# A change to a kernel

A Trainium2 kernel in Tile. Each change is traced through the code before it is run; then its result is given, and at the end why.

## The inputs

From the reference program:

~~~python
D_MODEL = 1024
BATCH = 1
SEQ = 1024
DEPTH = 2
N_A = DEPTH // 2
N_B = DEPTH - N_A
HEAD_DIM = 64
N_HEADS = D_MODEL // HEAD_DIM
N_META = 16
BLOCK = 128
PAD = BLOCK - N_META
D_DECAY_LORA = max(32, int(round(1.8 * D_MODEL ** 0.5 / 32)) * 32)
D_AAA_LORA = max(32, int(round(1.8 * D_MODEL ** 0.5 / 32)) * 32)
D_MV_LORA = max(32, int(round(1.3 * D_MODEL ** 0.5 / 32)) * 32)
D_GATE_LORA = max(32, int(round(0.6 * D_MODEL ** 0.8 / 32)) * 32)
D_FF = int(math.ceil(8 * D_MODEL / 3 / 256)) * 256
CONV_WIDTH = 3
GN_EPS = 64e-5
RMS_EPS = 1e-6
kernel_name = "yoco_rwkv7_stickbreaking_hybrid"
_drawn_inputs = setup_inputs
def setup_inputs(seed: int = 0) -> dict:
    key = jax.random.key(seed)
    ks = jax.random.split(key, 40)
    counter = iter(range(40))
    def nk():
        return ks[next(counter)]
    def nrm(shape, s):
        return jax.random.normal(nk(), shape, jnp.float32) * s
    def uni(shape, lo, hi):
        return jax.random.uniform(nk(), shape, jnp.float32, lo, hi)
    D, F2 = D_MODEL, 2 * D_FF
    nv = max(N_A - 1, 0)
    return {
        "x": nrm((BATCH, SEQ, D), 1.0),
        "meta_tokens": nrm((N_META, D), 1.0),
        "norm_mix_g": 1.0 + nrm((DEPTH, D), 0.02),
        "norm_ffn_g": 1.0 + nrm((DEPTH, D), 0.02),
        "ffn_up": nrm((DEPTH, D, F2), D ** -0.5),
        "ffn_conv_w": nrm((DEPTH, CONV_WIDTH, F2), CONV_WIDTH ** -0.5),
        "ffn_conv_b": nrm((DEPTH, F2), 0.01),
        "ffn_down": nrm((DEPTH, D_FF, D), D_FF ** -0.5),
        "rw_mix": uni((N_A, 6, D), 0.0, 1.0),
        "rw_wr": nrm((N_A, D, D), D ** -0.5),
        "rw_wk": nrm((N_A, D, D), D ** -0.5),
        "rw_wv": nrm((N_A, D, D), D ** -0.5),
        "rw_wo": nrm((N_A, D, D), D ** -0.5),
        "rw_w0": uni((N_A, D), -6.5, -1.0),
        "rw_w1": nrm((N_A, D, D_DECAY_LORA), D ** -0.5),
        "rw_w2": nrm((N_A, D_DECAY_LORA, D), 0.1 * D_DECAY_LORA ** -0.5),
        "rw_a0": nrm((N_A, D), 0.1),
        "rw_a1": nrm((N_A, D, D_AAA_LORA), D ** -0.5),
        "rw_a2": nrm((N_A, D_AAA_LORA, D), 0.1 * D_AAA_LORA ** -0.5),
        "rw_g1": nrm((N_A, D, D_GATE_LORA), D ** -0.5),
        "rw_g2": nrm((N_A, D_GATE_LORA, D), D_GATE_LORA ** -0.5),
        "rw_kk": 0.85 + nrm((N_A, D), 0.05),
        "rw_ka": 1.0 + nrm((N_A, D), 0.05),
        "rw_rk": nrm((N_A, N_HEADS, HEAD_DIM), 0.1),
        "rw_lnx_g": 1.0 + nrm((N_A, D), 0.02),
        "rw_lnx_b": nrm((N_A, D), 0.01),
        "rw_v0": 1.0 + nrm((nv, D), 0.1),
        "rw_v1": nrm((nv, D, D_MV_LORA), D ** -0.5),
        "rw_v2": nrm((nv, D_MV_LORA, D), 0.1 * D_MV_LORA ** -0.5),
        "kv_norm_g": 1.0 + nrm((D,), 0.02),
        "sb_wk": nrm((D, D), D ** -0.5),
        "sb_wv": nrm((D, D), D ** -0.5),
        "sb_wq": nrm((N_B, D, D), D ** -0.5),
        "sb_wo": nrm((N_B, D, D), D ** -0.5),
        "final_norm_g": 1.0 + nrm((D,), 0.02),
    }
def setup_inputs(seed=0):
    import zlib
    import numpy as np
    out = dict(_drawn_inputs(seed))
    spreads = {}
    factors = {'norm_ffn_g': 3.132,
     'ffn_conv_b': 6.061,
     'rw_w1': 8.0,
     'rw_w2': 8.0,
     'rw_lnx_g': 4.947,
     'rw_lnx_b': 8.0,
     'kv_norm_g': 16.108,
     'final_norm_g': 8.111}
    for name, (base, spread) in spreads.items():
        noise = np.random.default_rng([zlib.crc32(name.encode()), seed]).standard_normal(out[name].shape)
        drawn = base * np.exp(spread * noise) if base else spread * noise
        out[name] = __import__('jax').numpy.asarray(drawn.astype(out[name].dtype))
    for name, factor in factors.items():
        out[name] = (out[name] * factor).astype(out[name].dtype)
    return out
~~~

## The kernel

This version passes the check below. Parts that the changes do not touch are left out, as marked.

~~~python
# ... lines 1 to 4 stand in the diff
from concourse import mybir
from concourse.masks import make_identity
from concourse._compat import with_exitstack
F32 = mybir.dt.float32
F32R = mybir.dt.float32r
AF = mybir.ActivationFunctionType
ALU = mybir.AluOpType
PSUM = bass.MemoryType.PSUM
DRAM = bass.MemoryType.DRAM
P = 128
D = 1024
KT = 8
NMETA = 16
SEQ = 1024
L = NMETA + SEQ
NP = 8
FF = 2816
NF = FF // P
KAPPA = math.exp(-0.5)
GN_EPS = 64e-5
RMS_EPS = 1e-6
TT = 104
NT = L // TT
SEGS = [(0, 528), (528, 512)]
CHUNKS3 = [(0, 348), (348, 346), (694, 346)]
SEG_OFF = {0: 16, 1: 0}
class InOrder:
    def __init__(self, tc, eng):
        self.tc, self.eng = tc, eng
    def __getattr__(self, name):
        op = getattr(self.eng, name)
        return lambda *args, **kw: self.tc.keep_in_program_order(op(*args, **kw))
def halves(n):
    return [(0, n // 2), (n // 2, n // 2)]
@with_exitstack
def kernel_body(ctx: ExitStack, tc: tile.TileContext, a: dict, out: bass.AP):
    nc = tc.nc
    mm = nc.tensor.matmul
    V = nc.vector
    S = nc.scalar
    G = nc.gpsimd
    cp = ctx.enter_context(tc.tile_pool(name="cp", bufs=1))
    dr = ctx.enter_context(tc.tile_pool(name="dr", bufs=1, space=DRAM))
    MP = {"n": 0}
    WP = {}
    def mtile(shape, name, dt=F32R, i=None):
        if i is None:
            i = MP["n"] % 16
            MP["n"] += 1
        return MP["pool"].tile(shape, dt, tag=f"M{i}", bufs=1, name=name)
    def f(ap):
        return ap.bitcast(F32)
    def copy_act(o, i, scale=1.0):
        return S.activation(o, i, AF.Copy, scale=scale)
    @contextmanager
    def behind(*ins):
        with ExitStack() as e:
            for i in ins:
                e.enter_context(tc.issue_after(i.ins))
            yield
    ident = cp.tile([P, P], F32, name="ident")
    make_identity(nc, ident)
    ones = cp.tile([P, P], F32, name="ones")
    V.memset(ones, 1.0)
    rows = []
    base = {}
    def addp(name, ap2d, n):
        base[name] = sum(r[1] for r in rows)
        rows.append((ap2d, n))
    fl = {
        "norm_mix_g": (a["norm_mix_g"].rearrange("l (t p) -> (l t) p", p=P), 16),
        "mix": (a["rw_mix"].rearrange("o i (t p) -> (o i t) p", p=P), 48),
        "norm_ffn_g": (a["norm_ffn_g"].rearrange("l (t p) -> (l t) p", p=P), 16),
        "w0": (a["rw_w0"].rearrange("o (t p) -> (o t) p", p=P), 8),
        "a0": (a["rw_a0"].rearrange("o (t p) -> (o t) p", p=P), 8),
        "kk": (a["rw_kk"].rearrange("o (t p) -> (o t) p", p=P), 8),
        "ka": (a["rw_ka"].rearrange("o (t p) -> (o t) p", p=P), 8),
        "rk": (a["rw_rk"].rearrange("o (t h) d -> (o t) (h d)", h=2), 8),
        "lnx_g": (a["rw_lnx_g"].rearrange("o (t p) -> (o t) p", p=P), 8),
        "lnx_b": (a["rw_lnx_b"].rearrange("o (t p) -> (o t) p", p=P), 8),
# ... lines 85 to 119 left out
        wf = WP["pool"].tile([P, kt, m], F32, tag="wf", bufs=WP.get("wf", 2), name=f"wf_{name}")
# ... lines 121 to 125 left out
        wh = WP["pool"].tile([P, kt, m], F32R, tag="wh", name=f"wh_{name}")
        wl = WP["pool"].tile([P, kt, m], F32R, tag="wl", name=f"wl_{name}")
        copy_act(wh, wf)
        G.tensor_tensor(wl, wf, f(wh), op=ALU.subtract)
# ... lines 130 to 150 left out
    y_s = [[dr.tile([P, n], F32, name=f"y_s{i}{s}") for s, (_, n) in enumerate(SEGS)] for i in range(KT)]
    o_s = [dr.tile([P, L], F32, name=f"o_s{i}") for i in range(KT)]
    NS = 528
# ... lines 154 to 165 left out
    PC = kp.tile([P, 2, NP, NC], F32, name="PC")
    PC0 = kp.tile([P, NP], F32, name="PC0")
    def rwkv_project(ap, pa):
# ... lines 169 to 171 left out
        def pmm(*args, **kw):
            return tc.keep_in_program_order(mm(*args, **kw))
# ... lines 174 to 280 left out
        class Mixer:
            AHEAD = 6
            def __init__(self, s, jobs, hs=None):
                self.s, self.jobs, self.n = s, jobs, SEGS[s][1]
                self.t = -self.AHEAD
                self.st = [dict() for _ in jobs]
# ... lines 287 to 350 left out
        def lora_in(s, out):
# ... lines 352 to 357 left out
                nc.sync.dma_start(wf[:, :, 0:64], wview(a["rw_w1"][0], 0, 64))
                nc.sync.dma_start(wf[:, :, 64:128], wview(a["rw_a1"][0], 0, 64))
                W["wa"] = split_w(wf, P, f"wa{s}")
                wf = WP["pool"].tile([P, KT, P], F32, tag="wf", name=f"wf_g1{s}")
                nc.sync.dma_start(wf, wview(a["rw_g1"][0], 0, P))
                W["g"] = split_w(wf, P, f"g1{s}")
                wf = WP["pool"].tile([P, KT, 32], F32, tag="wf", name=f"wf_g1b{s}")
                nc.sync.dma_start(wf, wview(a["rw_g1"][0], P, 32))
                gh = ap.tile([P, KT, 32], F32R, tag="g1bh", name=f"g1bh{s}")
                gl = ap.tile([P, KT, 32], F32R, tag="g1bl", name=f"g1bl{s}")
                with behind(*begun) if s == 0 else nullcontext():
                    copy_act(gh, wf)
                    V.tensor_tensor(gl, wf, f(gh), op=ALU.subtract)
                W["gb"] = (gh, gl)
                fs = [ps_l] * 4 if len(hv) == 1 else [ps_l] * 4 + [ps_d] * 3 + [ps_n]
                for c0, cn in hv:
                    for nm in "wagb":
                        acc.setdefault(nm, []).append(fs.pop(0)(f"p{nm}{s}{c0}"))
            def add(nm, m, w, m0, X, kt):
                wh, wl = W[w]
                for h, (c0, cn) in enumerate(hv):
                    for j, (ww, xx) in enumerate(((wh, X[0]), (wh, X[1]), (wl, X[0]))):
                        pmm(
                            acc[nm][h][0:m, 0:cn], ww[:, kt, m0 : m0 + m], xx[:, c0 : c0 + cn],
                            start=kt == 0 and j == 0, stop=kt == KT - 1 and j == 2,
                        )
            def step(i, kt, X):
                if i == 1:
                    add("w", 64, "wa", 0, X, kt)
                elif i == 4:
                    add("a", 64, "wa", 64, X, kt)
                else:
                    add("g", P, "g", 0, X, kt)
                    add("b", 32, "gb", 0, X, kt)
            def finish():
                LW = ap.tile([P, 2, NS], F32R, tag="LW", name=f"LW{s}")
                GH = ap.tile([P, 2, NS], F32R, tag="GH", name=f"GH{s}")
                G3 = ap.tile([96, NS], F32R, tag="G3", name=f"G3{s}")
                tw, ta, tg, tb = (H(f"t{nm}{s}") for nm in "wagb")
                for h, (c0, cn) in enumerate(hv):
                    cs = slice(c0, c0 + cn)
                    S.activation(tw[0:64, cs], acc["w"][h][0:64, 0:cn], AF.Tanh)
                    copy_act(ta[0:64, cs], acc["a"][h][0:64, 0:cn])
                for h, (c0, cn) in enumerate(hv):
                    cs = slice(c0, c0 + cn)
                    S.activation(tg[:, cs], acc["g"][h][:, 0:cn], AF.Sigmoid)
                    S.activation(tb[0:32, cs], acc["b"][h][0:32, 0:cn], AF.Sigmoid)
                for j, t in enumerate((tw, ta)):
                    copy_act(LW[0:64, j, 0:n], t[0:64, 0:n])
                    V.tensor_tensor(LW[64:128, j, 0:n], t[0:64, 0:n], f(LW[0:64, j, 0:n]), op=ALU.subtract)
                copy_act(GH[:, 0, 0:n], tg[:, 0:n])
                V.tensor_tensor(GH[:, 1, 0:n], tg[:, 0:n], f(GH[:, 0, 0:n]), op=ALU.subtract)
                copy_act(G3[0:32, 0:n], tb[0:32, 0:n])
                copy_act(G3[64:96, 0:n], tb[0:32, 0:n])
                V.tensor_tensor(G3[32:64, 0:n], tb[0:32, 0:n], f(G3[0:32, 0:n]), op=ALU.subtract)
                out.update(LW=LW, GH=GH, G3=G3)
            return weights, step, finish
        def load_l2(p, s, cd):
            cs = slice(p * P, (p + 1) * P)
            l2 = ap.tile([P, 2, 2, P], F32, tag="l2r", bufs=1, name=f"l2_{p}{s}")
            for h in range(2):
                nc.sync.dma_start(l2[64 * h : 64 * h + 64, 0, 0, :], a["rw_w2"][0][:, cs])
                nc.sync.dma_start(l2[64 * h : 64 * h + 64, 0, 1, :], a["rw_a2"][0][:, cs])
            nc.sync.dma_start(l2[:, 1, 0, :], a["rw_g2"][0][0:128, cs])
            for h in range(3):
                nc.sync.dma_start(l2[32 * h : 32 * h + 32, 1, 1, :], a["rw_g2"][0][128:160, cs])
            l2h = ap.tile([P, 2, 2, P], F32R, tag="l2h", bufs=1, name=f"l2h_{p}{s}")
            l2l = ap.tile([P, 2, 2, P], F32R, tag="l2l", bufs=1, name=f"l2l_{p}{s}")
            copy_act(l2h[:, 0], l2[:, 0])
            V.tensor_tensor(l2l[:, 0], l2[:, 0], f(l2h[:, 0]), op=ALU.subtract)
            copy_act(l2h[:, 1, 0, :], l2[:, 1, 0, :])
            copy_act(l2h[0:96, 1, 1, :], l2[0:96, 1, 1, :])
            V.tensor_tensor(l2l[:, 1, 0, :], l2[:, 1, 0, :], f(l2h[:, 1, 0, :]), op=ALU.subtract)
            V.tensor_tensor(l2h[64:96, 1, 1, :], l2[64:96, 1, 1, :], f(l2h[64:96, 1, 1, :]), op=ALU.subtract)
            cd["l2"] = (l2h, l2l)
        def lora_wa(p, s, cd, lora):
            l2h, l2l = cd["l2"]
            LW = lora["LW"]
            for j, nm in enumerate("sa"):
                cd[nm] = H(f"{nm}{p}{s}")
# ... lines 438 to 444 stand in the diff
                    yield
        def lora_g(p, s, cd, lora):
            l2h, l2l = cd["l2"]
            GH, G3 = lora["GH"], lora["G3"]
            q, u = p // 2, p % 2
            n = SEGS[s][1]
            for nm in "gG":
                cd[nm] = H(f"{nm}{p}{s}")
            for c0, cn in cols(s):
                ps = ps_d(f"l2g{p}{s}{c0}")
                pmm(ps[:, 0:cn], l2h[:, 1, 0, :], GH[:, 0, c0 : c0 + cn], start=True, stop=False)
                pmm(ps[:, 0:cn], l2h[:, 1, 0, :], GH[:, 1, c0 : c0 + cn], start=False, stop=False)
                pmm(ps[:, 0:cn], l2l[:, 1, 0, :], GH[:, 0, c0 : c0 + cn], start=False, stop=False)
                pmm(ps[:, 0:cn], l2h[0:96, 1, 1, :], G3[:, c0 : c0 + cn], start=False, stop=True)
                copy_act(cd["g"][:, c0 : c0 + cn], ps[:, 0:cn])
                copy_act(cd["G"][:, c0 : c0 + cn], ps[:, 0:cn], scale=pc("lnx_g", p))
                yield
            nc.sync.dma_start(g_s[s][q][:, u, :], cd["G"][:, 0:n])
        def proj(p, s, cd, nm, X):
            cd[nm] = H(f"{nm}{p}{s}")
            wh, wl = cd["W" + nm]
            for c0, cn in cols(s):
                ps = ps_d(f"{nm}p{p}{s}{c0}")
                for k in range(KT):
                    xh, xl = X[k]
                    for j, (ww, xx) in enumerate(((wh, xh), (wh, xl), (wl, xh))):
                        pmm(
                            ps[:, 0:cn], ww[:, k, :], xx[:, c0 : c0 + cn],
                            start=k == 0 and j == 0, stop=k == KT - 1 and j == 2,
                        )
                    if len(cols(s)) == 1 and k == KT // 2 - 1:
                        yield
                copy_act(cd[nm][:, c0 : c0 + cn], ps[:, 0:cn])
                yield
        def prep(p, s, cd, nm):
            wn = "rw_w" + nm
            cd["W" + nm] = wprep(wview(a[wn][0], p * P, P), KT, P, f"{wn}{p}{s}")
        def stage_e(p, s, cd):
            o, n = SEGS[s]
            off = SEG_OFF[s]
            nm = f"{p}{s}"
            q, u = p // 2, p % 2
            sv, av, k, r, v, g = (cd[x] for x in "sakrvg")
            hv = cols(s)
            ps_e = ps_d if (s, p) == (0, NP - 1) else ps_l
            V.tensor_tensor_scan(
                sv[:, 0:n], scanm[:, 16 - off : 16 - off + n], sv[:, 0:n], 0.0, op0=ALU.mult, op1=ALU.add
            )
            sq = H(f"sq{nm}")
            S.activation(sq[:, 0:n], k[:, 0:n], AF.Square, scale=pc("kk", p))
            yield
            tn = 88 if n == 528 else 128
            nt = n // tn
            hw = n // 2
            ps = ps_n(f"hr_kk{nm}")
            for i in range(nt):
                pmm(ps[0:tn, 2 * i : 2 * i + 2], sq[:, i * tn : (i + 1) * tn], sel2, start=True, stop=True)
            rs = rsqrt_small(ps[0:tn, 0 : 2 * nt], tn, 2 * nt, 1.0, 0.0, 1e-24, f"kk{nm}")
            bcs = []
            for i in range(2):
                bc = ap.tile([P, nt // 2, 2, 64], F32, tag="bc", bufs=2, name=f"bc_kk{nm}{i}")
                V.tensor_copy(
                    bc[0:tn],
                    rs[:, i * nt : (i + 1) * nt].rearrange("p (i e) -> p i e", e=2).unsqueeze(3)
                    .broadcast_to([tn, nt // 2, 2, 64]),
                )
                bcs.append(bc)
            yield
            Pd = H(f"P{nm}")
            S.activation(Pd[:, 0:n], sv[:, 0:n], AF.Exp, scale=-KAPPA)
            iP = sv
            S.activation(iP[:, 0:n], sv[:, 0:n], AF.Exp, scale=KAPPA)
            yield
            kk = H(f"kk{nm}")
            for i in range(2):
                pr = ps_e(f"hp_kk{nm}{i}")
                for j in range(nt // 2):
                    pmm(
                        pr[:, j * tn : (j + 1) * tn], bcs[i][0:tn, j].rearrange("p e d -> p (e d)"),
                        ident[0:tn, 0:tn], start=True, stop=True,
                    )
                c0 = i * hw
                V.scalar_tensor_tensor(
                    kk[:, c0 : c0 + hw], k[:, c0 : c0 + hw], pc("kk", p), pr[:, 0:hw], op0=ALU.mult, op1=ALU.mult
                )
            yield
            V.tensor_scalar(sq[:, 0:n], av[:, 0:n], pc("ka", p), der[:, 48 + p : 49 + p], op0=ALU.mult, op1=ALU.add)
            G.tensor_tensor(k[:, 0:n], k[:, 0:n], sq[:, 0:n], op=ALU.mult)
            G.tensor_tensor(av[:, 0:n], kk[:, 0:n], av[:, 0:n], op=ALU.mult)
            rk = H(f"rk{nm}")
            V.scalar_tensor_tensor(rk[:, 0:n], r[:, 0:n], pc("rk", p), k[:, 0:n], op0=ALU.mult, op1=ALU.mult)
            w = 1024 + (64 if s == 0 else 0)
            BK = ap.tile([P, 1088], F32, tag="BK", bufs=1, name=f"BK{nm}")
            AR = ap.tile([P, 1088], F32, tag="AR", bufs=1, name=f"AR{nm}")
            sets = [(8, 64, off, 64, BK[:, 0:1024], AR[:, 0:1024], PC[:, s, p, :])]
            if s == 0:
                G.memset(BK[:, 1024:1088], 0.0)
                G.memset(AR[:, 1024:1088], 0.0)
                sets.append((1, 16, 0, 32, BK[:, 1024:1088], AR[:, 1024:1088], PC0[:, p : p + 1]))
            for nch, cl, o0, pad, tb, tr, pcs in sets:
                def dv(t, h, nch=nch, cl=cl):
                    return t.rearrange("p (c h t) -> p c h t", c=nch, h=2)[:, :, h, 0:cl]
                def sv3(t, nch=nch, cl=cl, o0=o0):
                    return t[:, o0 : o0 + nch * cl].rearrange("p (c t) -> p c t", t=cl)
                for e in range(2):
                    es = slice(64 * e, 64 * e + 64)
                    V.tensor_tensor(dv(tb, e)[es], sv3(av)[es], sv3(iP)[es], op=ALU.mult)
                    V.tensor_tensor(dv(tb, 1 - e)[es], sv3(k)[es], sv3(iP)[es], op=ALU.mult)
                G.tensor_tensor(dv(tr, 1), sv3(r), sv3(Pd), op=ALU.mult)
                V.scalar_tensor_tensor(
                    dv(tr, 0)[:, :, 1:cl], sv3(kk)[:, :, 1:cl], -1.0, sv3(Pd)[:, :, 0 : cl - 1], op0=ALU.mult, op1=ALU.mult
                )
                V.tensor_scalar(dv(tr, 0)[:, :, 0:1], sv3(kk)[:, :, 0:1], -1.0, None, op0=ALU.mult)
                V.tensor_copy(pcs.unsqueeze(2), sv3(Pd)[:, :, cl - 1 : cl])
            nc.sync.dma_start(BK_s[s][q][:, u, :], BK[:, 0:w])
            nc.sync.dma_start(AR_s[s][q][:, u, :], AR[:, 0:w])
            yield
            vc = H(f"vc{nm}")
            for c0, cn in hv:
                pm = ps_e(f"vm{nm}{c0}")
                pmm(pm[:, 0:cn], blkm, v[:, c0 : c0 + cn], start=True, stop=True)
                V.tensor_tensor(vc[:, c0 : c0 + cn], v[:, c0 : c0 + cn], pm[:, 0:cn], op=ALU.subtract)
            nc.sync.dma_start(vc_s[s][q][:, u, :], vc[:, 0:n])
            yield
            bv = sq
            for c0, cn in hv:
                pb = ps_e(f"bo{nm}{c0}")
                pmm(pb[:, 0:cn], blk, rk[:, c0 : c0 + cn], start=True, stop=True)
                V.tensor_tensor(bv[:, c0 : c0 + cn], pb[:, 0:cn], v[:, c0 : c0 + cn], op=ALU.mult)
# ... lines 574 to 586 stand in the diff
            for _ in lora_g(p, s, cd, lora):
                pass
            step()
            prep(p, s, cd, "v")
            for _ in proj(p, s, cd, "r", X["r"]):
                step()
                tick()
            nx = {}
            if p + 1 < NP:
                prep(p + 1, s, nx, "k")
                load_l2(p + 1, s, nx)
            for i, _ in enumerate(proj(p, s, cd, "v", X["v"])):
# ... lines 599 to 606 stand in the diff
                for got in mixer.finish(n):
                    if got:
                        X[got[0]].append(got[3])
                        yield
            with behind(*begun) if s == 0 else nullcontext():
                load_l2(0, s, cd)
            for i, _ in enumerate(mixes("k", 32)):
                if i == 1:
                    lora_finish()
            prep(0, s, cd, "k")
            prep(0, s, cd, "r")
            m = mixes("r", 40)
            for _ in proj(0, s, cd, "k", X["k"]):
                for _ in range(4):
                    next(m, None)
            for _ in m:
                pass
            prep(0, s, cd, "v")
            m = mixes("v", 48)
            for _ in proj(0, s, cd, "r", X["r"]):
                for _ in range(4):
                    next(m, None)
            for _ in m:
                pass
            nx = {}
            for _ in lora_wa(0, s, cd, lora):
                pass
            for _ in lora_g(0, s, cd, lora):
                pass
            prep(1, s, nx, "k")
            load_l2(1, s, nx)
            for _ in proj(0, s, cd, "v", X["v"]):
                pass
            return nx
        e = iter(())
        first = phase0()
        next(first)
        next(first)
        hn0 = next(first)
        begun = hn0.pop("first")
        mixer = Mixer(0, mix_jobs(), hn0)
        done = []
        for s in range(2):
            lora, X = {}, {nm: [] for nm in "krv"}
            weights, lora_step, lora_finish = lora_in(s, lora)
            weights()
            for got in done:
                lora_step(*got[1:])
            for got in mixer.finish(24):
                if got:
                    lora_step(*got[1:])
                    if got[1] == 5:
                        next(e, None)
                        if got[2] == 3:
                            next(first, None)
            for _ in e:
                pass
            cd = {}
            nx = first_pair(s, cd, mixer, lora, lora_finish, X)
            done = []
            if s == 0:
                mixer = Mixer(1, mix_jobs())
            def tick():
                for _ in range(2):
                    got = mixer.advance()
# ... lines 672 to 681 stand in the diff
        rp = late[0]
        def ps(tag, bufs):
            pb = (early if tag in "at" else late)[1]
            return lambda name: pb.tile([P, 512], F32, tag=tag, bufs=bufs, name=name)
        ps_a, ps_t, ps_n, ps_c, ps_d, ps_y = ps("a", 2), ps("t", 2), ps("n", 1), ps("c", 1), ps("d", 1), ps("y", 1)
        HP = 1500
        pin = tc.keep_in_program_order
        def pmm(*args, **kw):
            return tc.keep_in_program_order(mm(*args, **kw))
        def ptr(*args):
            return tc.keep_in_program_order(nc.tensor.transpose(*args))
        LQ = InOrder(tc, nc.sync)
        V = InOrder(tc, nc.vector)
        G = InOrder(tc, nc.gpsimd)
        size = dict(
            g=16, S=128, R=256, PS=128, y=1024, GB=1024, ysq=1024, XT=1024, Ar=2048, UV=2048, BKt=2048, KV=1024, AR=4096,
            BKa=1024, BKb=1024, Aa=2048, AT=2048, XL=512, prd=512, vc=1024, xx=512,
        )
        at_end = (
            "g0 g1 g2 S00 S01 S10 S11 S20 S21 S30 S31 R0 R1 PS0 PS1 y0 y1 GB ysq XT1 Ar1 UV1 BKt1 KV1 AR1"
        ).split()
        def place(tag, name):
            pool_ = late if tag in at_end else early
            return pool_[0].tile([P, size[tag.rstrip("0123")]], F32, tag=tag, bufs=1, name=name)
        XTs = [place(f"XT{i}", f"XTb{i}").rearrange("p (u c t) -> p u c t", u=2, c=NC) for i in range(2)]
        ARs = [place(f"AR{i}", f"ARz{i}").rearrange("p (u e x) -> p u e x", u=2, e=2) for i in range(3)]
        def clear(t, eng):
            eng.memset(t[64:128, :, 0, :], 0.0)
            G.memset(t[0:64, :, 1, :], 0.0)
        clear(ARs[0], V)
        Rs = [place(f"R{i}", f"Rz{i}").rearrange("p (u e d) -> p u e d", u=2, e=2) for i in range(2)]
        selw = rp.tile([P, 32], F32, name="selw")
        V.memset(selw, 0.0)
        V.tensor_copy(selw[:, 0:2], sel2)
        maskA = early[0].tile([P, 2, 64], F32, name="maskA")
        V.memset(maskA, 1.0)
        mask0 = early[0].tile([64, 2, 32], F32, name="mask0")
        V.memset(mask0, 1.0)
        for (mt, C) in ((maskA, 64), (mask0, 32)):
            for half in range(2):
                for col in range(2):
                    sl = mt[half * C : (half + 1) * C, col, :]
                    G.affine_select(
                        out=sl, in_=sl, compare_op=ALU.is_ge, fill=0.0,
                        base=-1 if col == 0 else 0, pattern=[[1, C]], channel_multiplier=-1,
                    )
        xinit = early[0].tile([P, 8, 2, 32], F32, name="xinit")
        V.memset(xinit, 1.0)
        for g in range(4):
            G.affine_select(
                out=xinit[32 * g : 32 * g + 32], in_=xinit[32 * g : 32 * g + 32], compare_op=ALU.is_equal, fill=0.0,
                base=g, pattern=[[4, 8], [0, 2], [-1, 32]], channel_multiplier=0,
            )
        state = {}
        def substitute(X, A, tmp, size, eng):
            for j in range(size - 1):
                ni = j // 4 + 1
                w = size - 1 - j
                if len(X.shape) == 4:
                    shp = [P, ni, 2, w]
                    aj = A[:, j : j + 1, :, j + 1 : size].broadcast_to(shp)
                    xj = X[:, 0:ni, :, j : j + 1].broadcast_to(shp)
                    tm = tmp[:, 0:ni, :, 0:w]
                    xo = X[:, 0:ni, :, j + 1 : size]
                else:
                    shp = [P, ni, w]
                    aj = A[:, j : j + 1, j + 1 : size].broadcast_to(shp)
                    xj = X[:, 0:ni, j : j + 1].broadcast_to(shp)
                    tm = tmp[:, 0:ni, 0:w]
                    xo = X[:, 0:ni, j + 1 : size]
                eng(j).tensor_tensor(tm, aj, xj, op=ALU.mult)
                yield
                eng(j).tensor_tensor(xo, xo, tm, op=ALU.add)
                yield
        later, evacs = [], []
        def flush(*lists, n=0):
            for x in lists or (evacs, later):
                while len(x) > n:
                    x.pop(0)()
        def norm_out(nm, y, nt, per, G1, B1, dst):
# ... lines 762 to 817 left out
        def first_chunk():
# ... lines 819 to 821 left out
            AR0, BK0 = (fa[:, j * 512 : j * 512 + 512].rearrange("p (n x) -> p n x", n=NP) for j in range(2))
            Aa0, Ar0 = (
                fa[0:64, j * 512 : j * 512 + 512].rearrange("p (n e x) -> p n e x", n=NP, e=2) for j in (2, 3)
            )
            vc0, g0, b0 = (fb[:, j * 128 : j * 128 + 128].rearrange("p (n x) -> p n x", n=NP) for j in range(3))
            y = fb[:, 384:512]
            AT0 = fb[:, 512:768].rearrange("p (j t) -> p j t", j=16)
            XT0 = fb[0:64, 768:1024].rearrange("p (n x) -> p n x", n=NP)
            KV0 = fg[0:64, 0:512].rearrange("p (n x) -> p n x", n=NP)
# ... lines 831 to 840 left out
            for e in range(2):
                rsl = slice(64 * e, 64 * e + 64)
                ps = ps_a(f"A0{e}")
                for p in range(NP):
                    pmm(ps[0:64, p * 64 : p * 64 + 64], BK0[rsl, p], AR0[rsl, p], start=True, stop=True)
                psv = ps[0:64].rearrange("p (c h t) -> p c h t", c=NP, h=2)
                for h, dst in ((0, Aa0), (1, Ar0)):
                    V.tensor_tensor(
                        dst[:, :, e, :], psv[:, :, h, :], mask0[:, h : h + 1, :].broadcast_to([64, NP, 32]), op=ALU.mult
                    )
            AD0 = dr.tile([2, NP, 16, 16], F32, name="AD0")
# ... lines 852 to 858 left out
            BKt0 = place("BKt1", "BKt0")[0:64, 0:1024].rearrange("p (n e x) -> p n e x", n=NP, e=2)
            UV0 = place("UV1", "UV0")[0:64, 0:1024].rearrange("p (n e x) -> p n e x", n=NP, e=2)
            G.memset(UV0, 0.0)
            for e in range(2):
                rsl = slice(64 * e, 64 * e + 64)
                ps = ps_t(f"bt0{e}")
                for p in range(NP):
                    ptr(ps[0:64, p * 64 : p * 64 + 64], BK0[rsl, p], ident[rsl, rsl])
                copy_act(BKt0[:, :, e, :], ps[0:64].rearrange("p (c x) -> p c x", c=NP))
            for p4 in range(0, NP, 4):
# ... lines 869 to 876 left out
            yield from substitute(XL0, AT0, pr0, 16, lambda j: G)
            G.memset(XT0, 0.0)
            XD0 = dr.tile([2, NP, 16, 16], F32, name="XD0")
# ... lines 880 to 886 left out
            for p in range(NP):
# ... lines 888 to 893 left out
            for p in range(NP):
# ... lines 895 to 897 left out
            pin(S.activation(UV0[0:32, :, 0, :], c2[0:32].rearrange("p (c d) -> p c d", c=NP), AF.Copy))
            copy_act(UV0[32:64, :, 1, :], c2[32:64].rearrange("p (c d) -> p c d", c=NP))
            c3 = ps_c("c30")
            for p in range(NP):
# ... lines 902 to 912 left out
            for p in range(NP):
# ... lines 914 to 922 left out
            def dst():
                for p in range(NP):
                    LQ.dma_start(y_s[p][0][:, 0:16], y[:, p * 16 : p * 16 + 16])
            yield from norm_out(
# ... lines 927 to 947 left out
        def stage_b(q, s, ed):
            Ar = place(f"Ar{q % 2}", f"Ar{q}{s}").rearrange("p (u c e t) -> p u c e t", u=2, c=NC, e=2)
            ed["Ar"] = Ar
            for u in range(2):
                yield from chunk_mats(f"{q}{s}", ed["BK"], ed["AR"], 1, Ar, u)
            flush(evacs)
            yield
        def stage_a(q, s, ed):
            nm = f"{q}{s}"
            AR = ARs[(4 * s + q) % 3]
            BK = [place(f"BK{'ab'[u]}{q % 2}", f"BK{u}_{nm}") for u in range(2)]
# ... lines 959 to 971 left out
            for u in range(2):
                yield from chunk_mats(nm, BK, AR, 0, Aa, u)
# ... lines 974 to 985 left out
        def stage_s(q, s, ed):
# ... lines 987 to 992 left out
            yield from substitute(XL, AT, prd, 32, lambda j: G if s + q else V)
# ... lines 994 to 1149 left out
        def stage_f(q, s, ed):
# ... lines 1151 to 1163 left out
            yield from norm_out(
# ... lines 1165 to 1169 left out
        eds = [dict() for _ in units]
# ... lines 1171 to 1175 left out
        by = {
            "A": (gA, 2), "B": (gB, 1), "S": (gS, 2), "s": (gS, 1), "x": (gX, 1), "X": (gX, 1),
            "V": (gV, 1), "T": (gT, 1), "F": (gF, -1), "P": (gA, 3),
        }
        before = {"S": gA, "x": gS}
# ... lines 1181 to 1188 left out
        def run(gs):
            for g in gs:
                for _ in g:
                    pass
# ... lines 1193 to 1220 left out
        for item in PRE:
            for x in needs.get(item[0], ""):
                run([first[x]])
            for _ in range(int(item[1:] or 1)):
# ... lines 1225 to 1232 left out
        for i, (q, s) in enumerate(units):
            seq = list(SEQ)
            def gap():
                if i == NU - 1:
                    for _ in range(NZ[0] if len(seq) < 24 - NZ[2] else 0):
# ... lines 1238 to 1252 left out
        for _ in gF[NU - 1]:
            for _ in range(NZ[1]):
                next(beside, None)
        return beside
    with tc.tile_pool(name="wpa", bufs=2) as WP["pool"], tc.tile_pool(name="ap", bufs=1) as ap_, tc.tile_pool(name="pa", bufs=1, space=PSUM) as pa_:
# ... lines 1258 to 1266 left out
    def run(gen):
        for _ in gen:
            pass
# ... lines 1270 to 1277 left out
        return ps.tile([P, 2, 512], F32, tag=tag, bufs=1, name=name)[:, :, 0:CH]
# ... lines 1279 to 1283 left out
    class Weights:
# ... lines 1285 to 1291 left out
        def tile(self, tag, name):
            return self.ready.pop(tag, None) or self.new(tag, f"{tag}_{name}")
# ... lines 1294 to 1296 left out
        def __init__(self, places, ps, raw=("r0", "r1"), hi=("h0", "h1"), lo=("l0", "l1")):
# ... lines 1298 to 1354 left out
    def rest():
# ... lines 1356 to 1361 left out
        def up_operands(l, c, pool, names=RIGHT):
            return {q: pool.tile([P, 2, 4, CH], F32R, name=f"{q}_{l}{c}") for q in names}
# ... lines 1364 to 1461 left out
        def up_conv(l, fi, u, up, t=None, act=None, n=L):
            cwb, cbb = base["conv_w"] + l * 132, base["conv_b"] + l * 44
            if t is None:
                t = [up.tile([P, L], F32, tag=f"t{j}", bufs=1 + j, name=f"t{j}_{l}{fi}")[:, 0:n] for j in range(2)]
# ... lines 1466 to 1492 left out
        def ffn_up(l, Q, W0, places, ps, u1, u2):
            count[0] = 0
            Ws = [W0] + [dict() for _ in range(NF - 1)]
            conv = iter(())
            for fi in range(NF):
                nm = f"{l}{fi}"
                up = u2 if fi % 2 else u1
                u = [up.tile([P, 2 + L], F32, tag=f"u{j}", bufs=1, name=f"u{j}_{nm}") for j in range(2)]
# ... lines 1501 to 1503 left out
                for cs in ((0,), (1,)) if fi == 0 else ((0, 1),):
                    with tc.high_priority(offset=HP0) if cs == (0,) else nullcontext():
                        for _ in up_products(nm, Ws[fi], Q, cs, [t[:, 2:] for t in u], ps, u1):
# ... lines 1507 to 1548 left out
        def ffn_down(l, dense, act, first, take):
# ... lines 1550 to 1554 left out
            for c in range(2):
                with tc.issue_after(last_row[0].ins):
                    X = [act_load(l, act, c, k) for k in range(NF)] if c else first[0]
# ... lines 1558 to 1575 left out
        def wo_half(l, c, es, dense, X, weights, resid, rows, late=False):
            nx = len(X)
# ... lines 1578 to 1580 left out
            def end(m, W, ps, h):
                dense.part(ps, W, X, nx - 1, nx)
# ... lines 1583 to 1585 left out
            for m in range(KT):
# ... lines 1587 to 1601 left out
                for k in range(nx - 1):
# ... lines 1603 to 1675 left out
        def layer_a(es):
# ... lines 1677 to 1693 left out
            X = [(mtile([P, L], f"bh{kt}"), mtile([P, L], f"bl{kt}")) for kt in range(KT)]
# ... lines 1695 to 1796 left out
        X, rep, dense, late = layer_a(es)
# ... lines 1798 to 1805 left out
    def attention(X, rep, dense, late, turn, after, h2_s, hp_s):
# ... lines 1807 to 1813 left out
        def pmm(*args, **kw):
            return tc.keep_in_program_order(mm(*args, **kw))
# ... lines 1816 to 1831 left out
        of = ta.tile([P, L], F32, name="ofe")
        cds = [dict() for _ in range(NP)]
        def load_w(p, nm):
            if p < NP:
# ... lines 1836 to 1909 left out
        slots = [(p, e, gi) for p in range(NP) for e in range(2) for gi in range(4)]
        sd = [dict(blk={}, wt=[]) for _ in slots]
# ... lines 1912 to 1958 left out
        def wv_pieces(n_):
# ... lines 1960 to 1983 left out
            def turn(pair):
                def go():
                    ps = ps_w(f"wt{nm}{pair[0]}")
                    wt = ta.tile([P, 2, 512], F32R, tag="WT", bufs=5, name=f"WT{nm}{pair[0]}")
                    hi_ = 0
                    used = []
                    for s_, kb in enumerate(pair):
# ... lines 1991 to 1998 left out
                    if len(pair) == 2 and used[1][1] > 256:
# ... lines 2000 to 2046 left out
        def merge(*lists):
            lists = [x for x in lists if x]
            tot = [sum(c for c, _ in x) for x in lists]
# ... lines 2050 to 2063 left out
        for j, (_, go) in enumerate(d0[0:24]):
# ... lines 2065 to 2068 left out
        for c0, cn in CHUNKS3:
# ... lines 2070 to 2124 left out
        for p in range(NP):
            nxt = dense_pieces(p + 1) if p + 1 < NP else out_pieces()
            for j in range(8):
                n_ = 8 * p + j
                if p + 1 < NP:
# ... lines 2130 to 2134 left out
                if p + 1 < NP:
# ... lines 2136 to 2162 left out
                if j % 4 == 3 and p + 1 < NP:
# ... lines 2164 to 2177 left out
def kernel(**inputs):
    import numpy as _np
    import concourse.bacc as _bacc
    import concourse.tile as _tile
    from concourse import mybir as _mybir
    from concourse.bass_utils import run_bass_kernel_spmd as _run
# ... lines 2184 to 2199 left out
~~~

## The check

Each version is built for the chip and then run in the instruction-level simulator with its race detector on. The run must end, and the outputs must be finite and agree with the reference within bounds. A version can fail by a data race, a semaphore race, a deadlock, NaN or inf, wrong values, a read of memory that it has not written, or a refusal by the build. The simulator fills memory that was never written with NaN and refuses most reads of bytes that still belong to an earlier tile. Tile gives a tile its slot at its first write; tiles of one tag take their slots in the order in which the code first writes them, while other ready work may be reordered; a deadlock over slots is found when the kernel is built. The race detector takes semaphore waits and drains, with what follows from them, as order. Queue order serves between TensorE's matmuls and transposes, except in the row-tile case below; on another engine it does not order a compute instruction's write after an earlier compute instruction's read, whatever the distance. It also counts as data races, when nothing orders them, two engines on one PSUM bank and 32-partition quadrant, reads included; two matmuls from different row tiles of one tiling mode into one bank and quadrant; and two Pool instructions in which different Q7 cores both read or both write the same 16 partitions, the cores being counted from each operand's start partition. A wait on an engine's compute instruction covers its earlier compute instructions. Most reads of SBUF or PSUM bytes last written under another tensor's name are refused, padding included.

## Change 1, to the kernel above

~~~diff
--- before.py
+++ after.py
@@ -1,4 +1,5 @@
 import math
+from itertools import chain
 from contextlib import ExitStack, contextmanager, nullcontext
 import concourse.bass as bass
 import concourse.tile as tile
@@ -438,7 +439,7 @@
                 for c0, cn in cols(s):
                     ps = ps_l(f"l2p{p}{s}{j}{c0}")
                     pmm(ps[:, 0:cn], l2h[:, 0, j, :], LW[:, j, c0 : c0 + cn], start=True, stop=False)
-                    pmm(ps[:, 0:cn], l2l[0:64, 0, j, :], LW[0:64, j, c0 : c0 + cn], start=False, stop=True)
+                    pmm(ps[:, 0:cn], l2l[:, 0, j, :], LW[:, j, c0 : c0 + cn], start=False, stop=True)
                     S.activation(
                         cd[nm][:, c0 : c0 + cn], ps[:, 0:cn], AF.Sigmoid, bias=pc("w0" if j == 0 else "a0", p)
                     )
@@ -574,13 +575,15 @@
             V.scalar_tensor_tensor(bv[:, 0:n], bv[:, 0:n], pc("lnx_b", p), g[:, 0:n], op0=ALU.add, op1=ALU.mult)
             nc.sync.dma_start(b_s[s][q][:, u, :], bv[:, 0:n])
             yield
-        def pair(s, p, cd, lora, X, e, tick):
+        def pair(s, p, cd, lora, X, old, e, tick):
             def step():
                 next(e, None)
             step()
             prep(p, s, cd, "r")
             for i, _ in enumerate(proj(p, s, cd, "k", X["k"])):
                 if i == 0:
+                    for _ in old:
+                        pass
                     step()
             for _ in lora_wa(p, s, cd, lora):
                 pass
@@ -599,8 +602,6 @@
                 if i == 0:
                     step()
                 tick()
-            for _ in e:
-                pass
             return nx
         def first_pair(s, cd, mixer, lora, lora_finish, X):
             def mixes(nm, n):
@@ -672,10 +673,10 @@
                     if got:
                         done.append(got)
             for p in range(1, NP):
-                e = stage_e(p - 1, s, cd)
+                old, e = e, stage_e(p - 1, s, cd)
                 cd = nx
-                nx = pair(s, p, cd, lora, X, e, tick if (s, p) == (0, NP - 1) else lambda: None)
-            e = stage_e(NP - 1, s, cd)
+                nx = pair(s, p, cd, lora, X, old, e, tick if (s, p) == (0, NP - 1) else lambda: None)
+            e = chain(e, stage_e(NP - 1, s, cd))
         for _ in e:
             pass
     def rwkv_chain(late, early, last):
~~~

### Trace

1. Hunks in order.
   - Hunk 1 imports `chain`.
   - Hunk 2: the second `lora_wa` matmul reads all 128 partitions of `l2l[:, 0, j, :]` and `LW[:, j, ...]` instead of partitions 0 to 63. It writes the same `ps_l` tile.
   - Hunk 3: `pair` takes `old` and drains it at the first yield of the "k" projection.
   - Hunk 4: `pair` no longer drains `e` at its end.
   - Hunk 5: the loop hands the previous `e` on as `old`. After the loop, `e = chain(e, stage_e(NP - 1, s, cd))`. The PSUM tags touched include those of `ps_l` and `ps_d`; the SBUF tiles include those of `H`.

2. Hunk 2, written bytes. `V.tensor_tensor(l2l[:, 0], l2[:, 0], f(l2h[:, 0]), ...)` writes all 128 partitions of both j. `l2[64 * h : 64 * h + 64, 0, ...]` is loaded for h = 0 and 1, so rows 64 to 127 repeat rows 0 to 63. `LW[0:64, j, 0:n]` and `LW[64:128, j, 0:n]` are both written in `finish`, over 0:n, which covers every `c0 : c0 + cn`. Nothing unwritten is read.

3. Hunk 2, values. The first matmul gives high weight times (high + low) input. The second gave low weight times high input; it now also adds low times low. That term belongs to the exact product, so the result is at least as close. Both matmuls now contract K = 128 from partition 0, so both use the whole row range of the array, and no new pair of row tiles arises in one bank. This hunk is sound.

4. How much of `stage_e` remains when `pair` returns? Its yields come after: `sq` (1), `bcs` (2), `iP` (3), `kk` (4), the BK/AR DMAs (5), the `vc` DMA (6), the `b_s` DMA (7). So there are seven bodies. Steps in `pair`: one at the start, one at the k projection's i == 0, one after `lora_g`, one per yield of the r projection, one at the v projection's i == 0. For s = 0, n = 528 exceeds a 512-column bank, so `cols` gives two halves and `proj` yields twice. For s = 1 there is one column block, with a yield at k = 3 and one at the end, again two. The total is 1 + 1 + 1 + 2 + 1 = 6. The removed loop ran body 7, so exactly body 7 is now left over: the `bo` matmuls, `bv` and the `b_s` DMA.

5. Middle trip, p = 3: `old` is `stage_e(1)` with body 7 left. The new `e` runs body 1, then proj k block 0 runs in `ps_d`, then body 7 runs `pb = ps_e(...)` from `ps_l`. Can the longer life of `sq`, `rk`, `v`, `g` starve the `H` slots? The definition of `H` is left out. At that point the live set is those four, pair 2's k, s, a, g, r, v, and the new sq and k, about 12. At step 5 of a pair the passing code already holds s, a, k, r, v, g, sq, P, kk, rk plus the next pair's k, s, a, g, r, which is more. Body 7's matmuls need `ps_l`, which is free of long holders there, so they can run without the new `H` tiles. No failure is visible in the middle trips.

6. First trip, s = 0, p = 1: `old` is `iter(())` after its drain, hence empty. For s = 1, p = 1 `old` is the exhausted chain. Both are harmless.

7. Last trip for s = 0. After p = 7, `e` is `stage_e(6, 0)` with body 7 left, and the chain puts `stage_e(7, 0)` behind it. Nothing drains it before s = 1 begins. There the order is `weights()`, then `lora_step` over `done`, then `mixer.finish(24)` with `next(e, None)` whenever `got[1] == 5`. So body 7 of `stage_e(6, 0)` is issued inside the LoRA accumulation of segment 1. Which banks does it use?

8. In `stage_e`, `ps_e = ps_d if (s, p) == (0, NP - 1) else ps_l`. For p = 6 that is `ps_l`; only p = 7 is diverted to `ps_d`. In `lora_in` with s = 1, `len(hv) == 1`, so `fs = [ps_l] * 4`: the accumulators w, a, g, b are four `ps_l` tiles.

9. How many slots has `ps_l`? Its definition is left out, but for s = 0 `fs` is `[ps_l] * 4 + [ps_d] * 3 + [ps_n]`: eight accumulators are open together. The Trainium skill's page on PSUM gives eight banks per partition, and each PSUM tile is padded to at least one bank. Eight open tiles fill all eight, so the split is 4 + 3 + 1 and `ps_l` has exactly four slots.

10. Run of the first `got[1] == 5`: `lora_step` has just done `add("g", ...)` and `add("b", ...)`. The job order is left out; with i = 1 and 4 before 5, either per kt or job by job, w and a have also been written. Four `ps_l` slots are held. `next(e)` then emits `pmm(pb[:, 0:cn], blk, rk[...])` into a fifth `ps_l` tile.

11. Can a slot come free? Tiles g and b still need matmuls up to kt = 7; those are `pmm`, kept in program order behind the `bo` matmul. Their release needs `finish`, which reads them afterwards. Might w be released early, if its own matmuls are complete, by the Tanh in `finish` moving ahead? That Tanh makes the first write of `tw`, an `H` tile. If `H` is one tag, `tw` is first written after `kk` of `stage_e(7, 0)`, which `e` emits earlier. That `kk` needs the `hp_kk` matmuls, also pinned behind `bo`. If jobs run per kt, w's later matmuls are themselves behind `bo`. Either way the cycle closes: `bo` waits for an accumulator's slot, and each accumulator waits for work behind `bo`.

12. The remaining escape is a job order with 5 ahead of 1 or 4, which the printed lines do not show. The names "wagb" and the stepping of `e` at job 5 as the tail of the work speak against it. The end of s = 1 is harmless: the final `for _ in e` drains the chain with no accumulators open.

13. Weighing: hunk 2 and the middle pairs hold. The forecast is a slot deadlock on the four-slot `ps_l` tag, met when the kernel is built, as body 7 of `stage_e(6, 0)` falls among segment 1's four open LoRA accumulators. The `ps_d` exception covers only the last pair. No data race or value fault is met before it.

Verdict before the run: it deadlocks (chance of passing: 7 in 100).

### Result

The version deadlocked.

~~~text
DeadlockException: Deadlock detected!
Tile l2h_11_4215 (needed by I-4217, InstActivation from kernel.py::59) is waiting for a slot of tag 'l2h' of pool 'ap' (bufs=1); all of that tag's slots are held by l2h_01_3902.
Tile l2_21_4393 (needed by I-4394, InstDMACopy from kernel.py::420) is waiting for a slot of tag 'l2r' of pool 'ap' (bufs=1); all of that tag's slots are held by l2_11_4206.
Tile wf_rw_wv01_4103 (needed by I-4104, InstDMACopy from kernel.py::122) is waiting for a slot of tag 'wf' of pool 'wpa' (bufs=2); all of that tag's slots are held by wf_rw_wk01_3997, wf_rw_wr01_4003.
Tile bo600_3576 (needed by I-3577, InstMatmult from kernel.py::174) is waiting for a slot of tag 'l' of pool 'pa' (bufs=4); all of that tag's slots are held by pa10_3556, pb10_3558, pg10_3557, pw10_3555.
Tile wh_rw_wk01_3999 (needed by I-4001, InstActivation from kernel.py::59) is waiting for a slot of tag 'wh' of pool 'wpa' (bufs=2); all of that tag's slots are held by wh_g11_3545, wh_wa1_3539.
If the tiles on a line above must be live at the same time, raise bufs= for their tag or give some of them another tag.
  line 2197, in kernel: with _tile.TileContext(nc, schedule_with_timeline_sim=True) as tc:
~~~

## Trying a fix

Steps 7 to 11 found it: `bo600_3576` (I-3577) is body 7 of `stage_e(6, 0)`, waiting for tag 'l' (bufs=4), held by `pw10_3555`, `pa10_3556`, `pg10_3557` and `pb10_3558`. A repair can drain that body before segment 1 opens them; the loop's end does so.

~~~diff
--- before.py
+++ after.py
@@ -677,4 +677,6 @@
                 cd = nx
                 nx = pair(s, p, cd, lora, X, old, e, tick if (s, p) == (0, NP - 1) else lambda: None)
+            for _ in e:
+                pass
             e = chain(e, stage_e(NP - 1, s, cd))
         for _ in e:
~~~

Body 7 of `stage_e(6, 0)` is issued right after the last pair, where the passing kernel had it, so only `stage_e(7, 0)`, diverted to `ps_d`, meets the four accumulators. Middle pairs keep the later drain and the widened matmul stays. The remaining risk is segment 1's middle pairs, which the deadlock hid: `sq`, `rk`, `v` and `g` live longer in `H` slots whose count is left out. Segment 0 scheduled the same pattern, which makes this risk small. Chance of passing: 91 in 100.

The patched version passed the check.

The run confirms that draining `stage_e(6, 0)` after the pair loop removes the deadlock, and that segment 1's middle pairs, which it had hidden, pass too; the patched version was not run on a chip. It gives up only the carry of body 7 past the loop. The added drain runs in both segments, although the message reports only segment 0's carry, and it leaves `chain` an exhausted first part; the later drain inside `pair` and the widened matmul stay, though no run tested either alone. "`H` slots whose count is left out" leaves that small risk a guess, which the pass settles.

## Why change 1 failed

The rule is that a tile asking for a slot of a full tag waits until one holder is released, and if every holder's release needs work pinned behind the waiter, none ever is. Tile gives slots at first writes, in the order in which the code writes the tiles of one tag, and `pmm` keeps the matmuls in program order.

Before the change, the drain that ended `pair` finished `stage_e(6, 0)` before segment 1 opened its accumulators, and the `(0, NP - 1)` test sent `stage_e(7, 0)` to `ps_d`.

On a chip. The build stops while the instructions are being ordered, so no program exists and nothing reaches a chip.

The trace in hindsight. Steps 7 to 11 decided it. Step 9 inferred four slots from the printed `fs` list, as the definition of `ps_l` is left out, and the message bears the number out. Step 10 and the doubt in step 12 rested on the left-out job order; the message shows the tiles of w and a still held, which closes that escape. Step 11's branch about `tw` and `kk` leaned on the unseen `H` and is not settled by the message. Steps 2, 3 and 5, on the widened matmul and the middle pairs, agree with the patched version, which keeps both and passes.

To carry over. When a generator's final drain is moved later, count its steps against its yields and follow the leftover body past the last loop trip. Check which PSUM tag it requests there, whether open accumulators already hold every slot, and whether any of them can be released without work that is ordered behind the request.
